# Transformer layer: two FFNs, gated linear attention plus pattern-masked softmax attention

A Trainium2 kernel in raw Bass, and a series of changes to it. Each change is traced through the code, then its result is given.

The kernel runs one transformer layer on transposed activations `x`: a half-weighted FFN, a mixer of gated linear attention and eight softmax heads, a second FFN and a final norm. Weights stream as numbered units into two `raw` slots; the scalar engine rounds each into `w_hi`, the vector engine forms the remainder `w_lo`, and the tensor engine adds three products per step in a PSUM bank. The counts `w_in`, `w_round`, `w_split`, `tile_done` and `tile_out` order these stages and the reuse of slots and banks. In attention the scores run `AHEAD` = 6 row blocks in front: the vector engine masks them and takes the maximum, the scalar engine exponentiates, and the tensor engine transposes the strips against a diagonal of reciprocal sums before it weighs the values. GPSIMD prepares the angles of the rotary tables and makes some of the products and squares, and every order between engines is a written semaphore wait.

## The inputs

The reference program's inputs, by name, type and shape:

~~~text
x: float32 [1, 512, 1024]
positions: int32 [1, 512]
ffn1_norm: float32 [1, 1024]
ffn1_w1: float32 [1, 1024, 2816]
ffn1_w3: float32 [1, 1024, 2816]
ffn1_w2: float32 [1, 2816, 1024]
mix_norm: float32 [1, 1024]
w_in: float32 [1, 1024, 3088]
gla_w_a2: float32 [1, 16, 256]
gla_b_a: float32 [1, 256]
gla_out_norm: float32 [1, 512]
att_out_norm: float32 [1, 512]
w_out: float32 [1, 1024, 1024]
ffn2_norm: float32 [1, 1024]
ffn2_w1: float32 [1, 1024, 2816]
ffn2_w3: float32 [1, 1024, 2816]
ffn2_w2: float32 [1, 2816, 1024]
final_norm: float32 [1024]
~~~

## The kernel

This version passes the check below. Parts that the changes do not touch are left out, as marked.

~~~python
import math
from contextlib import ExitStack
import numpy as np
import concourse.bass as bass
from concourse import mybir
F32 = mybir.dt.float32
F32R = mybir.dt.float32r
I32 = mybir.dt.int32
U32 = mybir.dt.uint32
ALU = mybir.AluOpType
ACT = mybir.ActivationFunctionType
P = 128
D = 1024
S = 512
KC = D // P
ST = S // P
D_FF = 2816
FT = D_FF // P
PARTS = ((0, 12), (12, 22))
GLA_W, GLA_H, GLA_DV, GLA_DK, GLA_KW, GLA_RANK, CHUNK = 512, 4, 128, 64, 256, 16, 64
ATT_W, ATT_H, HD, ROT = 512, 8, 64, 16
NCH = S // CHUNK
EPS = 1e-6
THETA = 500000.0
PATTERNS = ((128, 1), (512, 4), (2048, 16))
GQ, GK, GV, GR, GA, AQ, AK, AV = 0, 256, 512, 1024, 1536, 1552, 2064, 2576
T_GQ, T_GK, T_GR, T_AQ, T_AK, T_GA = 0, 2, 4, 8, 9, 16
UP_W, A_W, V_W = 2 * D, 2 * D, 4 * S
FFN_UNITS = FT + 2 * KC
FFN_TILES = 2 * FT + 2 * KC
MIX_UNITS = 1 + 4 + 2 + 2 + 4 + 4
MIX_TILES = 1 + 16 + 8 + 8
BANK_CREDIT = 4
G_FFN1, G_MIX, G_FFN2, G_FINAL, G_GLA, G_ATT, G_BA = 0, 8, 16, 24, 32, 36, 40
N_GAINS = 42
C_ID, C_ONE, C_STRIP, C_TRI, C_SCAN, C_FREQ, C_SGN, C_EPS = 0, 128, 256, 768, 1280, 1792, 1793, 1794
N_CONST = 1795
AHEAD = 6
NORM = {0: 0, 2: 4}
MAGIC = 1.5 * 2.0 ** 23
TWO_PI = (6.28125, 0.00193500518798828125, 2 * math.pi - 6.28125 - 0.00193500518798828125)
SCORE_SCALE = HD ** -0.5
FAR = -1e30
def layer_program(nc, xT_in, positions, gains_in, up1, down1, w_proj, w_ga, w_v, w_a2, w_o, up2, down2,
                  const_in, outT):
    ctx = ExitStack()
    with ctx:
        def sb(name, shape, dt=F32, scope=ctx):
            return scope.enter_context(nc.sbuf_tensor(name, shape, dt))
        def sem(name):
            return ctx.enter_context(nc.semaphore(name))
# ... lines 52 to 79 left out
        ffn_mem = {1: ffn_memory(1)}
        mix = ExitStack()
        projT = sb("projT", [P, 17, S], F32, mix)
        v_att = sb("v_att", [P, ST, ATT_W], F32, mix)
        v_gla = sb("v_gla", [P, ST, GLA_W], F32, mix)
        gt = [[sb(f"gt{n}_{p}", [P, S], F32, mix) for p in range(2)] for n in range(3)]
        mx = sb("mx", [P, 4 * ATT_H], F32, mix)
        negm = sb("negm", [P, 4 * ATT_H], F32, mix)
        den = sb("den", [P, 4 * ATT_H], F32, mix)
        rden = sb("rden", [P, 4 * ATT_H], F32, mix)
        late = ExitStack()
        probs = [sb(f"probs{j}", [P, 10 * P], F32, late) for j in range(2)]
        probsT = [sb(f"probsT{j}", [P, ST, S], F32, late) for j in range(2)]
        NDIAG = 8
# ... lines 94 to 111 left out
        ps = [ctx.enter_context(nc.psum_tensor(f"bank{b}", [P, S], F32)) for b in range(8)]
# ... lines 113 to 149 left out
        z_out = sem("z_out")
        act_step = sem("act_step")
        log_done = sem("log_done")
        gr_done = sem("gr_done")
        s_done = sem("s_done")
        s_masked = sem("s_masked")
        negm_done = sem("negm_done")
        exp_done = sem("exp_done")
        rden_done = sem("rden_done")
        diag_done = sem("diag_done")
        pt_done = sem("pt_done")
        pt_out = sem("pt_out")
        o_done = sem("o_done")
# ... lines 163 to 182 left out
        u_done = sem("u_done")
        state_done = sem("state_done")
        og_done = sem("og_done")
        att_scaled = sem("att_scaled")
        gla_scaled = sem("gla_scaled")
        fin_done = sem("fin_done")
        stored = sem("stored")
        block = ctx.enter_context(nc.Block())
        first_squares = [sumsq, square, rstd, ffn_mem[1][2]]
        U_MIX, U_FFN2 = FFN_UNITS, FFN_UNITS + MIX_UNITS
        T_MIX, T_FFN2 = FFN_TILES, FFN_TILES + MIX_TILES
        N_UNITS = 2 * FFN_UNITS + MIX_UNITS
        def ffn_phases(u0, t0):
            out = []
            for a, b in PARTS:
# ... lines 198 to 202 left out
        def hidden(phase):
            return next(b - a for a, b in PARTS if a == phase[4])
# ... lines 205 to 212 left out
        def _(sp):
            def load(u, i, src):
                if not (isinstance(i, int) and u + 2 * i < 2):
                    sp.wait_ge(w_split, u - 1 + 2 * i)
                sp.dma_start(raw[u % 2][:, 0:src.shape[-1]], src).then_inc(w_in[u % 2], 16)
            def phase(u0, n, source):
                peeled = u0 == 0
                if peeled:
                    sp.dma_start(raw[0][:, 0:D], source(0)[:, 0:D]).then_inc(w_first, 16)
                    sp.dma_start(raw[0][:, D:UP_W], source(0)[:, D:UP_W]).then_inc(w_in[0], 16)
                    load(1, 0, source(1))
                with sp.Fori(int(peeled), n // 2) as i:
                    for j in range(2):
                        load(u0 + j, i, source(2 * i + j))
            def ffn(base, up, down):
                for kind, u0, _, n, a in ffn_phases(base, 0):
                    if kind == "up":
                        phase(u0, n, lambda f: up[f + a])
                    else:
                        phase(u0, n, lambda m: down[0 if a == 0 else 1][m])
            ffn(0, up1, down1)
            load(U_MIX, 0, w_ga)
            phase(U_MIX + 1, 4, lambda n: w_proj[n])
            phase(U_MIX + 5, 4, lambda n: w_v[n])
            phase(U_MIX + 9, 4, lambda n: w_proj[n + 4])
            phase(U_MIX + 13, 4, lambda n: w_o[n])
            ffn(U_FFN2, up2, down2)
            for m in range(0, KC, 2):
                sp.wait_ge(fin_done, m + 1)
                sp.dma_start(outT[m], x[:, m, :]).then_inc(stored, 16)
            sp.wait_ge(stored, 16 * KC)
        @block.gpsimd
        def _(pool):
            count = [0]
            def step(ins):
                count[0] += 1
                ins.then_inc(pool_step, 1)
                pool.wait_ge(pool_step, count[0])
            for m in range(KC // 2, KC):
                pool.wait_ge(x_in[m // 2], 16)
                if m == KC // 2:
                    step(nc.gpsimd.tensor_tensor(rope_s[:], x[:, m, :], x[:, m, :], ALU.mult))
                else:
                    step(nc.gpsimd.tensor_tensor(part[:], x[:, m, :], x[:, m, :], ALU.mult))
                    step(nc.gpsimd.tensor_tensor(rope_s[:], rope_s[:], part[:], ALU.add))
            pool.wait_ge(sums_done, 1)
            pool.wait_ge(pos_landed, 16)
            pool.wait_ge(const_landed, 32)
            step(nc.gpsimd.tensor_copy(ang[:], pos_i[:]))
            step(nc.gpsimd.tensor_scalar(ang[:], ang[:], const[:, C_FREQ:C_FREQ + 1], None, ALU.mult))
            for table, quarter in ((rope_s, 0.0), (rope_c, 0.25)):
                step(nc.gpsimd.tensor_scalar(turn[:], ang[:], 1 / (2 * math.pi), quarter, ALU.mult, ALU.add))
                step(nc.gpsimd.tensor_scalar(turn[:], turn[:], MAGIC, None, ALU.add))
                step(nc.gpsimd.tensor_scalar(turn[:], turn[:], -MAGIC, None, ALU.add))
                left = ang
                for c in TWO_PI:
                    step(nc.gpsimd.tensor_scalar(part[:], turn[:], c, None, ALU.mult))
                    step(nc.gpsimd.tensor_tensor(table[:], left[:], part[:], ALU.subtract))
                    left = table
                if quarter:
                    step(nc.gpsimd.tensor_scalar(table[:], table[:], math.pi / 2, None, ALU.add))
                last = nc.gpsimd.tensor_scalar(table[:], table[:], 3.1415925, -3.1415925, ALU.min, ALU.max)
                last.then_inc(ang_sin, 1)
            for n in range(2 * ST):
                pool.wait_ge(rope_scaled, 2)
                pool.wait_ge(rope_shuf, n + 1)
                t = T_AQ + n
                nc.gpsimd.tensor_tensor(projT[:, t, :], projT[:, t, :], rope_c[:], ALU.mult).then_inc(rope_cos, 1)
            pool.wait_ge(rope_done, 2 * ST)
            for n in range(3):
                pool.wait_ge(o_out, 2 * n + 2)
                o = projT[:, T_AQ + 2 * n, :]
                if n == 0:
                    nc.gpsimd.tensor_tensor(rope_s[:], o, o, ALU.mult).then_inc(att_squares, 1)
                else:
                    pool.wait_ge(att_squares, n)
                    step(nc.gpsimd.tensor_tensor(rope_c[:], o, o, ALU.mult))
                    nc.gpsimd.tensor_tensor(rope_s[:], rope_s[:], rope_c[:], ALU.add).then_inc(att_squares, 1)
        @block.scalar
        def _(act):
            def split(u, i, size):
                act.wait_ge(w_in[u % 2], 16 * (u // 2 + 1) + 16 * i)
                nc.scalar.activation(w_hi[u % 2][:, 0:size], raw[u % 2][:, 0:size], ACT.Copy).then_inc(w_round, 1)
            def split_next(u, i, tiles):
                if isinstance(i, int):
                    u, i = u + 2 * i, 0
                if u + 2 < N_UNITS:
                    act.wait_ge(tile_done, tiles)
                    split(u + 2, i, unit_size(u + 2))
            def round_h(layer, m, col):
                nc.scalar.activation(h_hi[:, m, :], x[:, m, :], ACT.Copy,
                                     scale=gains[:, col + m, :]).then_inc(h_round, 1)
            def square_x(layer, m):
                act.wait_ge(sq_added, 9 * (layer - 1) + 1 + m)
                act.nop(nofuse=True)
                nc.scalar.activation(square[:], x[:, m, :], ACT.Square).then_inc(sq_done, 1)
            def root(n):
                act.wait_ge(sums_out, n + 1)
                nc.scalar.activation(rstd[:], rstd[:], ACT.Sqrt).then_inc(root_done, 1)
            def ffn(layer, base, tbase, g_hi, gate, prod, next_gain):
                gb = FT * (layer // 2)
                for kind, u0, t0, n, a in ffn_phases(base, tbase):
                    def up(i, j):
                        f = 2 * i + j
                        t = t0 + 2 * f
                        act.wait_ge(tile_out, BANK_CREDIT + t + 1)
                        nc.scalar.activation(gate[:], gate[:], ACT.Silu).then_inc(silu_done, 1)
                        split_next(u0 + j, i, t + 2)
                        act.wait_ge(g_mul, gb + a + f + 1)
                        nc.scalar.activation(g_hi[:, f, :], prod[:], ACT.Copy).then_inc(g_round, 1)
                    def down(i, j):
                        m = 2 * i + j
                        if a:
                            act.wait_ge(tile_out, BANK_CREDIT + t0 + m + 1)
                            if layer == 0:
                                round_h(1, m, next_gain)
                            square_x(layer + 1, m)
                        split_next(u0 + j, i, t0 + m + 1)
                    step = up if kind == "up" else down
                    if kind == "up" and a == 0:
                        root(NORM[layer])
                    if kind == "down" and a and layer == 2:
                        nc.scalar.activation(credit[:], credit[:], ACT.Sqrt)
                    with act.Fori(0, n // 2 - 1) as i:
                        for j in range(2):
                            step(i, j)
                    for j in range(2):
                        step(n // 2 - 1, j)
            act.dma_start(gains[:].rearrange("p n a -> p (n a)"), gains_in).then_inc(gains_in_sem, 16)
            for j in range(4):
                act.dma_start(x[:, 2 * j:2 * j + 2, :],
                              xT_in[2 * j:2 * j + 2].rearrange("c p s -> p c s")).then_inc(x_in[j], 16)
            act.dma_start(const[:], const_in).then_inc(const_landed, 16)
            act.dma_start(wa2[:], w_a2).then_inc(const_landed, 16)
            act.dma_start(pos_i[:], positions.partition_broadcast(P)).then_inc(pos_landed, 16)
            act.wait_ge(w_first, 16)
            nc.scalar.activation(w_hi[0][:, 0:D], raw[0][:, 0:D], ACT.Copy).then_inc(first_round, 1)
            act.wait_ge(gains_in_sem, 16)
            for m in range(KC):
                act.wait_ge(x_in[m // 2], 16)
                round_h(0, m, G_FFN1)
            act.wait_ge(w_in[0], 16)
            nc.scalar.activation(w_hi[0][:, D:UP_W], raw[0][:, D:UP_W], ACT.Copy).then_inc(w_round, 1)
            for m, out in enumerate(first_squares):
                nc.scalar.activation(out[:], x[:, m, :], ACT.Square).then_inc(first_sq, 1)
# ... lines 358 to 365 left out
            U, T = U_MIX, T_MIX
# ... lines 367 to 403 left out
            def move_tiles(n):
                for w in range(2):
                    t = T + 17 + 2 * n + w
                    act.wait_ge(tile_done, t + 1)
                    act.wait_ge(tile_out, BANK_CREDIT + t)
                    nc.scalar.activation(projT[:, T_AQ + 2 * n + w, :], ps[2 * (n % 2) + w][:],
                                         ACT.Copy).then_inc(tile_out, 1)
            for g in range(GLA_H):
                act.wait_ge(og_done, g + 1)
                nc.scalar.activation(o_gla[g][:], ps[4 + g][:], ACT.Copy).then_inc(og_copied, 1)
                nc.scalar.activation(sq_gla[g], ps[4 + g][:], ACT.Square).then_inc(og_squared, 1)
            move_tiles(0)
            split_next(U + 9, 0, T + 19)
            for g in range(GLA_H):
                act.wait_ge(gla_sums_done, g + 1)
                nc.scalar.activation(sq_gla[g], ps[4 + g][:], ACT.Ln, bias=const[:, C_EPS:C_EPS + 1],
                                     scale=1.0 / GLA_DV).then_inc(gla_ln, 1)
            for g in range(GLA_H):
                act.wait_ge(gla_ln, g + 1)
                nc.scalar.activation(sq_gla[g], sq_gla[g], ACT.Exp, scale=-0.5).then_inc(gla_rstd, 1)
            move_tiles(1)
            split_next(U + 10, 0, T + 21)
            def exp_scores(q):
                h, i = q // 4, q % 4
                off = P * i * (i + 1) // 2
                strip = probs[h % 2][:, off:off + P * (i + 1)]
                act.wait_ge(negm_done, q + 1)
                nc.scalar.activation(strip, strip, ACT.Exp, bias=negm[:, q:q + 1],
                                     accum_out=den[:, q:q + 1]).then_inc(exp_done, 1)
            def move_probsT(h, i):
                act.wait_ge(pt_done, 4 * h + i + 1)
                if h >= 2:
                    act.wait_ge(o_done, h - 1)
                nc.scalar.activation(probsT[h % 2][:, 0:i + 1, i * P:(i + 1) * P],
                                     ps[i][:, 0:(i + 1) * P].rearrange("p (j q) -> p j q", q=P),
                                     ACT.Copy).then_inc(pt_out, 1)
            def high_concat(g):
                act.wait_ge(tile_done, T + 25)
                act.wait_ge(gla_scaled, g + 1)
                nc.scalar.activation(h_hi[:, g, :], o_gla[g][:], ACT.Copy).then_inc(h_round, 1)
            exp_scores(0)
            exp_scores(1)
            move_tiles(2)
            split_next(U + 11, 0, T + 23)
            exp_scores(2)
            exp_scores(3)
            exp_scores(4)
            move_tiles(3)
            split_next(U + 12, 0, T + 25)
            exp_scores(5)
            for h in range(ATT_H):
                for i in range(4):
                    if 4 * h + i + AHEAD < 4 * ATT_H:
                        exp_scores(4 * h + i + AHEAD)
                    move_probsT(h, i)
                if 2 <= h <= 5:
                    high_concat(h - 2)
            act.wait_ge(sums_out, 4)
            nc.scalar.activation(nrm[:, 1, :], nrm[:, 0, :], ACT.Sqrt).then_inc(root_done, 1)
            for k in range(4):
                act.wait_ge(att_scaled, k + 1)
                nc.scalar.activation(h_hi[:, 4 + k, :], projT[:, T_AQ + 2 * k, :], ACT.Copy).then_inc(h_round, 1)
            UO, TO = U + 13, T + 25
            for n in range(3):
                split_next(UO + n, 0, TO + 2 * n + 2)
                for m in (2 * n, 2 * n + 1):
                    act.wait_ge(tile_out, BANK_CREDIT + TO + m + 1)
                    square_x(2, m)
            act.wait_ge(tile_out, BANK_CREDIT + TO + 7)
            square_x(2, 6)
            for m in range(KC):
                if m < KC - 1:
                    act.wait_ge(h_free, m + 1)
                else:
                    act.wait_ge(tile_out, BANK_CREDIT + TO + 8)
                round_h(2, m, G_FFN2)
            square_x(2, 7)
            split_next(UO + 3, 0, TO + 8)
            ffn(2, U_FFN2, T_FFN2, ffn_mem[2][0], ffn_mem[2][2], ffn_mem[2][3], None)
            act.wait_ge(sums_out, 6)
            nc.scalar.activation(nrm[:, 1, :], nrm[:, 0, :], ACT.Sqrt).then_inc(root_done, 1)
            for m in range(1, KC, 2):
                act.wait_ge(fin_done, m + 1)
                act.dma_start(outT[m], x[:, m, :]).then_inc(stored, 16)
        @block.vector
        def _(dve):
            def split(u, i, size):
                dve.wait_ge(w_round, u + 1 + 2 * i)
                nc.vector.tensor_tensor(w_lo[u % 2][:, 0:size], raw[u % 2][:, 0:size],
                                        w_hi[u % 2][:, 0:size].bitcast(F32), ALU.subtract).then_inc(w_split, 1)
            def split_next(u, i):
                if isinstance(i, int):
                    u, i = u + 2 * i, 0
                if u + 2 < N_UNITS:
                    split(u + 2, i, unit_size(u + 2))
            def low_h(count, m, col):
                dve.wait_ge(h_round, count + 1)
                nc.vector.scalar_tensor_tensor(h_lo[:, m, :], x[:, m, :], gains[:, col + m, :],
                                               h_hi[:, m, :].bitcast(F32), ALU.mult, ALU.subtract).then_inc(h_ready, 1)
            def clear_sums():
                nc.vector.memset(sumsq[:], 0.0).then_inc(sq_added, 1)
            def add_square(layer, m):
                dve.wait_ge(sq_done, 8 * (layer - 1) + m + 1)
                dve.wait_ge(sq_added, 9 * (layer - 1) + m + 1)
                nc.vector.tensor_tensor(sumsq[:], sumsq[:], square[:], ALU.add).then_inc(sq_added, 1)
# ... lines 509 to 515 left out
            def ffn(layer, base, tbase, g_hi, g_lo, gate, prod, norm_diag, next_gain):
                gb = FT * (layer // 2)
                for kind, u0, t0, n, a in ffn_phases(base, tbase):
                    def up(i, j):
                        f = 2 * i + j
                        t = t0 + 2 * f
                        dve.wait_ge(tile_done, t + 1)
                        nc.vector.tensor_tensor(gate[:], ps[2 * j][:], rstd[:], ALU.mult).then_inc(tile_out, 1)
                        dve.wait_ge(tile_done, t + 2)
                        nc.vector.tensor_tensor(prod[:], ps[2 * j + 1][:], rstd[:], ALU.mult).then_inc(tile_out, 1)
                        dve.wait_ge(silu_done, gb + a + f + 1)
                        dve.wait_ge(tile_out, BANK_CREDIT + t + 2)
                        nc.vector.tensor_tensor(prod[:], prod[:], gate[:], ALU.mult).then_inc(g_mul, 1)
                        split_next(u0 + j, i)
                        dve.wait_ge(g_round, gb + a + f + 1)
                        nc.vector.tensor_tensor(g_lo[:, f, :], prod[:], g_hi[:, f, :].bitcast(F32),
                                                ALU.subtract).then_inc(g_ready, 1)
                        dve.wait_ge(g_ready, gb + a + f + 1)
                    def down(i, j):
                        m = 2 * i + j
                        dve.wait_ge(tile_done, t0 + m + 1)
                        nc.vector.scalar_tensor_tensor(x[:, m, :], ps[4 + j][:], 0.5, x[:, m, :],
                                                       ALU.mult, ALU.add).then_inc(tile_out, 1)
                        if a:
                            if layer == 0:
                                low_h(8 + m, m, next_gain)
                            add_square(layer + 1, m)
                        split_next(u0 + j, i)
                    step = up if kind == "up" else down
                    if kind == "up" and a == 0:
                        mean_square(NORM[layer], ps[6][:], D, rstd[:])
                        reciprocal_root(NORM[layer], rstd[:])
                        clear_sums()
                    with dve.Fori(0, n // 2 - 1) as i:
                        for j in range(2):
                            step(i, j)
                    for j in range(2):
                        step(n // 2 - 1, j)
            nc.vector.memset(credit[:], 0.0).then_inc(tile_out, BANK_CREDIT)
            dve.wait_ge(first_round, 1)
            nc.vector.tensor_tensor(w_lo[0][:, 0:D], raw[0][:, 0:D], w_hi[0][:, 0:D].bitcast(F32),
# ... lines 557 to 578 left out
            U, T = U_MIX, T_MIX
# ... lines 580 to 592 left out
            def rotate(n):
                t = T_AQ + n
                dve.wait_ge(tile_out, BANK_CREDIT + T + 17 + n + 1)
                if n == 0:
                    dve.wait_ge(et_done, 2)
                if n > 1:
                    dve.wait_ge(rope_done, n - 1)
                half = ROT // 2
                shuffled = (square, sumsq)[n % 2]
                nc.vector.stream_shuffle(shuffled[:], projT[:, t, :],
                                         [(c + half) % ROT if c < ROT else c for c in range(32)]).then_inc(rope_shuf, 1)
                dve.wait_ge(rope_shuf, n + 1)
                nc.vector.tensor_tensor(shuffled[:], shuffled[:], rope_s[:], ALU.mult).then_inc(rope_sin, 1)
            def rotated(n):
                t = T_AQ + n
                dve.wait_ge(rope_sin, n + 1)
                dve.wait_ge(rope_cos, n + 1)
                nc.vector.tensor_tensor(projT[:, t, :], projT[:, t, :], (square, sumsq)[n % 2][:],
                                        ALU.add).then_inc(rope_done, 1)
            def rotate_pair(n):
                rotate(2 * n)
                rotate(2 * n + 1)
                rotated(2 * n)
                rotated(2 * n + 1)
            def mask_scores(q):
                h, i = q // 4, q % 4
                off, width = P * i * (i + 1) // 2, P * (i + 1)
                dve.wait_ge(s_done, q + 1)
                if h >= 2:
                    dve.wait_ge(pt_done, 4 * (h - 2) + i + 1)
                nc.vector.tensor_tensor_reduce(out=probs[h % 2][:, off:off + width], in0=ps[4 + i % 2][:, 0:width],
                                               in1=const[:, C_STRIP + S - width:C_STRIP + S],
                                               scale=SCORE_SCALE, scalar=-3e38, op0=ALU.add, op1=ALU.max,
                                               accum_out=mx[:, q:q + 1]).then_inc(s_masked, 1)
                dve.wait_ge(s_masked, q + 1)
                nc.vector.tensor_scalar(negm[:, q:q + 1], mx[:, q:q + 1], -1.0, None, ALU.mult).then_inc(negm_done, 1)
            def scaled_identity(q):
                dve.wait_ge(exp_done, q + 1)
                nc.vector.reciprocal(rden[:, q:q + 1], den[:, q:q + 1]).then_inc(rden_done, 1)
                dve.wait_ge(rden_done, q + 1)
                if q >= NDIAG:
                    dve.wait_ge(pt_done, q - NDIAG + 1)
                nc.vector.tensor_scalar(diag[:, q % NDIAG, :], ident, rden[:, q:q + 1], None,
                                        ALU.mult).then_inc(diag_done, 1)
            def move_out(h):
                r = HD * (h % 2)
                dve.wait_ge(o_done, h + 1)
                nc.vector.tensor_copy(projT[r:r + HD, T_AQ + 2 * (h // 2), :], ps[6 + h % 2][r:r + HD, :]).then_inc(o_out, 1)
# ... lines 641 to 671 left out
                        else:
                            dve.wait_ge(state_done, 2 * c + p - 1)
                            ins = nc.vector.scalar_tensor_tensor(
                                state[p][:, c + 1, :], state[p][:, c, :],
                                gt[0][p][:, c * CHUNK + CHUNK - 1:c * CHUNK + CHUNK], u, ALU.mult, ALU.add)
                        ins.then_inc(state_done, 1)
            def gla_scaled_output(g):
                o = o_gla[g][:]
                dve.wait_ge(gla_rstd, g + 1)
                dve.wait_ge(og_copied, g + 1)
                nc.vector.tensor_tensor(o, o, sq_gla[g], ALU.mult).then_inc(gla_half, 1)
                dve.wait_ge(gla_half, g + 1)
                nc.vector.scalar_tensor_tensor(o, o, gains[:, G_GLA + g, :], projT[:, T_GR + g, :],
                                               ALU.mult, ALU.mult).then_inc(gla_scaled, 1)
            def low_concat(pos, k, tile):
                dve.wait_ge(h_round, 16 + pos + 1)
                nc.vector.tensor_tensor(h_lo[:, k, :], tile, h_hi[:, k, :].bitcast(F32), ALU.subtract).then_inc(h_ready, 1)
            def narrow_norm(n, k, bank, width, diags):
                v, y, z = nrm[:, 0, :], nrm[:, 1, :], nrm[:, 2, :]
                mean_square(n, ps[bank][:, 0:ST], width, v)
                reciprocal_root(n, y)
                chain(nc.vector.tensor_tensor(z, y, y, ALU.mult))
                chain(nc.vector.scalar_tensor_tensor(z, z, -0.5, v, ALU.mult, ALU.mult))
                chain(nc.vector.scalar_tensor_tensor(y, z, 1.5, y, ALU.add, ALU.mult))
                for t in range(ST):
                    last = nc.vector.tensor_scalar(diags[:, t, :], ident, y[:, t:t + 1], None, ALU.mult)
                    last.then_inc(norm_diag_done, 1)
            for g in range(GLA_H):
                nc.vector.memset(att_g[g][:], 0.0).then_inc(dve_step, 1)
# ... lines 701 to 742 left out
            scaled_identity(1)
            scaled_identity(2)
            rotate_pair(2)
            mask_scores(4)
            scaled_identity(3)
            mask_scores(5)
            split_next(U + 12, 0)
            scaled_identity(4)
            for h in range(ATT_H):
                for i in range(4):
                    q = 4 * h + i + AHEAD
                    if q < 4 * ATT_H:
                        mask_scores(q)
                    if q - 1 < 4 * ATT_H:
                        scaled_identity(q - 1)
                if h == 1:
                    rotate_pair(3)
                if h:
                    move_out(h - 1)
                if 2 <= h <= 5:
                    gla_scaled_output(h - 2)
                if 3 <= h <= 6:
                    low_concat(h - 3, h - 3, o_gla[h - 3][:])
            move_out(ATT_H - 1)
            o = projT[:, T_AQ + 6, :]
            dve.wait_ge(o_out, ATT_H)
            chain(nc.vector.tensor_tensor(square[:], o, o, ALU.mult))
            dve.wait_ge(att_squares, 3)
            nc.vector.tensor_tensor(rope_s[:], rope_s[:], square[:], ALU.add).then_inc(att_squares, 1)
            dve.wait_ge(pt_done, 4 * ATT_H)
            narrow_norm(3, 0, 4, ATT_W, diag)
            for k in range(4):
                dve.wait_ge(rstd_wide, 1)
                o = projT[:, T_AQ + 2 * k, :]
                nc.vector.scalar_tensor_tensor(o, o, gains[:, G_ATT + k, :], ps[5][:],
# ... lines 778 to 782 left out
            UO, TO = U + 13, T + 25
            for m in range(KC):
# ... lines 785 to 787 left out
                dve.wait_ge(tile_done, TO + m + 1)
                nc.vector.tensor_tensor(x[:, m, :], x[:, m, :], ps[m % 4][:], ALU.add).then_inc(tile_out, 1)
                if m == KC - 1:
                    low_h(24 + m, m, G_FFN2)
                if m % 2 and m < KC - 1:
                    split_next(UO + m // 2, 0)
                add_square(2, m)
            split_next(UO + 3, 0)
            ffn(2, U_FFN2, T_FFN2, *ffn_mem[2], None)
            narrow_norm(5, 1, 7, D, ffn_mem[2][4])
            dve.wait_ge(rstd_wide, 2)
            for m in range(KC):
                nc.vector.scalar_tensor_tensor(x[:, m, :], x[:, m, :], gains[:, G_FINAL + m, :], ps[6][:],
                                               ALU.mult, ALU.mult).then_inc(fin_done, 1)
        @block.tensor
        def _(pe):
            def product(out, a_hi, a_lo, b_hi, b_lo, first, last):
                nc.tensor.matmul(out, a_hi, b_hi, start=first, stop=False)
                nc.tensor.matmul(out, a_hi, b_lo, start=False, stop=False)
                return nc.tensor.matmul(out, a_lo, b_hi, start=False, stop=last)
            def tile_of(slot, w, bank, order=range(KC), wait=None, base=0, hidden_g=None):
                m_hi, m_lo = hidden_g or (h_hi, h_lo)
                for pos, k in enumerate(order):
                    if wait is not None:
                        pe.wait_ge(wait, base + pos + 1)
                    col = (w * KC + k) * P if hidden_g is None else k * P
                    last = product(ps[bank][:], w_hi[slot][:, col:col + P], w_lo[slot][:, col:col + P],
                                   m_hi[:, k, :], m_lo[:, k, :], pos == 0, pos == len(order) - 1)
                last.then_inc(tile_done, 1)
            def channel_sums(n, bank, squares):
                nc.tensor.matmul(ps[bank][:], ones, squares, start=True, stop=True).then_inc(sums_done, 1)
            def ffn(layer, base, tbase, g_hi, g_lo, gate, prod, norm_diag):
                gb = FT * (layer // 2)
                for kind, u0, t0, n, a in ffn_phases(base, tbase):
                    def up(i, j, first=False):
                        if first and layer == 0:
                            pe.wait_ge(first_split, 1)
                        else:
                            pe.wait_ge(w_split, u0 + j + 1 + 2 * i)
                        for w in range(2):
                            if w and first and layer == 0:
                                pe.wait_ge(w_split, 1)
                            t = t0 + 4 * i + 2 * j + w
                            pe.wait_ge(tile_out, t + BANK_CREDIT - 3)
                            tile_of((u0 + j) % 2, w, 2 * j + w, wait=h_ready if first and w == 0 else None,
                                    base=12 * layer)
                        if first and layer == 0:
                            pe.wait_ge(const_landed, 32)
                            pe.wait_ge(first_sum, KC // 2 - 1)
                            nc.tensor.matmul(ps[6][:], ones, sumsq[:], start=True, stop=False)
                            pe.wait_ge(pool_step, KC - 1)
                            nc.tensor.matmul(ps[6][:], ones, rope_s[:], start=False, stop=True).then_inc(sums_done, 1)
                        elif first:
                            pe.wait_ge(sq_added, 9 * layer)
                            pe.wait_ge(tile_out, BANK_CREDIT + t0)
                            channel_sums(NORM[layer], 6, sumsq[:])
                    def down(i, j, first=False):
                        t = t0 + 2 * i + j
                        pe.wait_ge(w_split, u0 + j + 1 + 2 * i)
                        pe.wait_ge(tile_out, t + BANK_CREDIT - 1)
                        tile_of((u0 + j) % 2, 0, 4 + j, order=range(parts[a]), wait=g_ready if first else None,
                                base=gb + a, hidden_g=(g_hi, g_lo))
                    step = up if kind == "up" else down
                    step(0, 0, first=kind == "down" or a == 0)
                    step(0, 1)
                    with pe.Fori(1, n // 2) as i:
                        for j in range(2):
                            step(i, j)
            parts = {a: b - a for a, b in PARTS}
            ffn(0, 0, 0, *ffn_mem[1])
            pe.wait_ge(w_split, U_MIX + 1)
            pe.wait_ge(tile_out, BANK_CREDIT + T_MIX - 1)
            tile_of(U_MIX % 2, 0, 4, wait=h_ready, base=8)
            pe.wait_ge(sq_added, 9)
# ... lines 862 to 866 left out
            U, T = U_MIX, T_MIX
# ... lines 868 to 962 left out
            def transpose_probs(h, i):
                q = 4 * h + i
                off = P * i * (i + 1) // 2
                pe.wait_ge(diag_done, q + 1)
                if h:
                    pe.wait_ge(pt_out, q - 3)
                else:
                    pe.wait_ge(tile_out, BANK_CREDIT + T + (23 if i < 2 else 25))
                for j in range(i + 1):
                    last = nc.tensor.matmul(ps[i][:, j * P:(j + 1) * P], probs[h % 2][:, off + j * P:off + (j + 1) * P],
                                            diag[:, q % NDIAG, :], start=True, stop=True)
                last.then_inc(pt_done, 1)
            def weigh_values(h):
                r = HD * (h % 2)
                pe.wait_ge(pt_out, 4 * h + 4)
                if h >= 2:
                    pe.wait_ge(o_out, h - 1)
                else:
                    pe.wait_ge(gla_ln, 4)
                for j in range(ST):
                    last = nc.tensor.matmul(ps[6 + h % 2][r:r + HD, j * P:S], v_att[:, j, h * HD:(h + 1) * HD],
                                            probsT[h % 2][:, j, j * P:S], start=j == 0, stop=j == ST - 1)
                last.then_inc(o_done, 1)
# ... lines 986 to 993 left out
            scores(0, 3)
            pe.wait_ge(w_split, U + 13)
            pe.wait_ge(tile_out, BANK_CREDIT + T + 21)
            tile_of((U + 12) % 2, 0, 2)
            scores(1, 0)
# ... lines 999 to 1002 left out
                    q = 4 * h + i + AHEAD
                    if q < 4 * ATT_H:
                        scores(q // 4, q % 4)
                    transpose_probs(h, i)
                    if i == 1 and h:
                        weigh_values(h - 1)
            weigh_values(ATT_H - 1)
            UO, TO = U + 13, T + 25
            def token_sums(bank, squares):
                for t in range(ST):
                    last = nc.tensor.matmul(ps[bank][:, t:t + 1], squares[:, t * P:(t + 1) * P], ones[:, 0:1],
                                            start=True, stop=True)
                last.then_inc(sums_done, 1)
            def spread(n, bank, diags):
                pe.wait_ge(norm_diag_done, ST * (n + 1))
                for t in range(ST):
                    last = nc.tensor.matmul(ps[bank][:, t * P:(t + 1) * P], ones, diags[:, t, :], start=True, stop=True)
                last.then_inc(rstd_wide, 1)
            def half_tile(m, chunks, first, last_of_tile, wait_base=None):
                w, slot = m % 2, (UO + m // 2) % 2
                for k in chunks:
                    if wait_base is not None:
                        pe.wait_ge(h_ready, wait_base + k + 1)
                    col = (w * KC + k) * P
                    ins = product(ps[m % 4][:], w_hi[slot][:, col:col + P], w_lo[slot][:, col:col + P],
                                  h_hi[:, k, :], h_lo[:, k, :], first and k == chunks[0],
                                  last_of_tile and k == chunks[-1])
                    if m == KC - 1 and k < KC - 1:
                        ins.then_inc(h_free, 1)
                if last_of_tile:
                    ins.then_inc(tile_done, 1)
            pe.wait_ge(w_split, UO + 2)
            for m in range(4):
                pe.wait_ge(pt_out, 4 * ATT_H)
                half_tile(m, range(4), True, False, 16 if m == 0 else None)
                if m == 0:
                    pe.wait_ge(att_squares, 4)
                    pe.wait_ge(s_masked, 4 * ATT_H)
                    token_sums(4, rope_s[:])
                if m == 2:
                    spread(0, 5, diag)
            for m in range(4):
                half_tile(m, range(4, 8), False, True, 16 if m == 0 else None)
            for m in range(4, KC):
                pe.wait_ge(w_split, UO + m // 2 + 1)
                pe.wait_ge(tile_out, BANK_CREDIT + TO + m - 3)
                half_tile(m, range(KC), True, True)
            ffn(2, U_FFN2, T_FFN2, *ffn_mem[2])
            pe.wait_ge(sq_added, 27)
            token_sums(7, sumsq[:])
            spread(1, 6, ffn_mem[2][4])
def _constants():
    c = np.zeros((P, N_CONST), np.float32)
    row = np.arange(P)
    c[:, C_ID:C_ID + P] = np.eye(P)
    c[:, C_ONE:C_ONE + P] = 1.0
    dist = (S - P + row)[:, None] - np.arange(S)[None, :]
    seen = sum(((dist >= 0) & (dist % d == 0) & (dist // d <= w // d)).astype(np.float64) for w, d in PATTERNS)
    c[:, C_STRIP:C_STRIP + S] = np.where(seen > 0, np.log(np.maximum(seen, 1)) / SCORE_SCALE, FAR)
    tri = (row[:, None] // CHUNK == row[None, :] // CHUNK) & (row[:, None] <= row[None, :])
    c[:, C_TRI:C_TRI + S] = np.tile(tri, (1, ST))
    c[:, C_SCAN:C_SCAN + S] = (np.arange(S) % CHUNK != 0)[None, :]
    dim = row % HD
    freq = np.float32(THETA) ** (-np.arange(0, ROT, 2, dtype=np.float32) / np.float32(ROT))
    c[:, C_FREQ] = np.where(dim < ROT, freq[dim % (ROT // 2)], 0.0)
    c[:, C_EPS] = EPS
    c[:, C_SGN] = np.where(dim < ROT // 2, -1.0, np.where(dim < ROT, 1.0, 0.0))
    return c
def _blocks(w, width=P):
    k, n = w.shape
    return w.reshape(k // P, P, n // width, width).transpose(2, 1, 0, 3).reshape(n // width, P, k // P * width)
def kernel(x, positions, ffn1_norm, ffn1_w1, ffn1_w3, ffn1_w2, mix_norm, w_in, gla_w_a2, gla_b_a, gla_out_norm,
# ... lines 1075 to 1077 left out
    def col(v):
        return np.asarray(v).reshape(-1, P).T
    def ffn(w1, w3, w2):
        up = np.concatenate([_blocks(np.asarray(w1)[0]), _blocks(np.asarray(w3)[0])], axis=2)
        w2 = np.asarray(w2)[0]
        return up, [_blocks(w2[a * P:b * P]) for a, b in PARTS]
    def pairs(b):
        n, p, w = b.shape
        return b.reshape(n // 2, 2, p, w).transpose(0, 2, 1, 3).reshape(n // 2, p, 2 * w)
    def values(w):
        return w.reshape(2, 4, P, S).transpose(0, 2, 1, 3).reshape(2, P, 4 * S)
# ... lines 1089 to 1109 left out
    ap = {k: nc.dram_tensor("in_" + k, v.shape, mybir.dt.from_np(v.dtype), kind="ExternalInput").ap() for k, v in arrays.items()}
    outT = nc.dram_tensor("outT", (KC, P, S), F32, kind="ExternalOutput").ap()
# ... lines 1112 to 1117 left out
~~~

## The check

Each version is built for the chip and then run in the instruction-level simulator with its race detector on. The run must end, and the outputs must be finite and agree with the reference within bounds. A version can fail by a data race (a PSUM bank conflict among them), a semaphore race, a deadlock, NaN or inf, wrong values, a read of memory that it has not written, or a refusal by the build. The simulator fills memory that was never written with NaN and refuses most reads of bytes that still belong to an earlier tile.

## Change 1, to the kernel above

~~~diff
--- before.py
+++ after.py
@@ -219,8 +219,14 @@
                 peeled = u0 == 0
                 if peeled:
                     sp.dma_start(raw[0][:, 0:D], source(0)[:, 0:D]).then_inc(w_first, 16)
+                    for j in range(4):
+                        sp.dma_start(x[:, 2 * j:2 * j + 2, :],
+                                     xT_in[2 * j:2 * j + 2].rearrange("c p s -> p c s")).then_inc(x_in[j], 16)
                     sp.dma_start(raw[0][:, D:UP_W], source(0)[:, D:UP_W]).then_inc(w_in[0], 16)
                     load(1, 0, source(1))
+                    sp.dma_start(const[:], const_in).then_inc(const_landed, 16)
+                    sp.dma_start(wa2[:], w_a2).then_inc(const_landed, 16)
+                    sp.dma_start(pos_i[:], positions.partition_broadcast(P)).then_inc(pos_landed, 16)
                 with sp.Fori(int(peeled), n // 2) as i:
                     for j in range(2):
                         load(u0 + j, i, source(2 * i + j))
@@ -339,12 +345,6 @@
                     for j in range(2):
                         step(n // 2 - 1, j)
             act.dma_start(gains[:].rearrange("p n a -> p (n a)"), gains_in).then_inc(gains_in_sem, 16)
-            for j in range(4):
-                act.dma_start(x[:, 2 * j:2 * j + 2, :],
-                              xT_in[2 * j:2 * j + 2].rearrange("c p s -> p c s")).then_inc(x_in[j], 16)
-            act.dma_start(const[:], const_in).then_inc(const_landed, 16)
-            act.dma_start(wa2[:], w_a2).then_inc(const_landed, 16)
-            act.dma_start(pos_i[:], positions.partition_broadcast(P)).then_inc(pos_landed, 16)
             act.wait_ge(w_first, 16)
             nc.scalar.activation(w_hi[0][:, 0:D], raw[0][:, 0:D], ACT.Copy).then_inc(first_round, 1)
             act.wait_ge(gains_in_sem, 16)
@@ -675,11 +675,13 @@
                                 state[p][:, c + 1, :], state[p][:, c, :],
                                 gt[0][p][:, c * CHUNK + CHUNK - 1:c * CHUNK + CHUNK], u, ALU.mult, ALU.add)
                         ins.then_inc(state_done, 1)
-            def gla_scaled_output(g):
+            def gla_head_norm(g):
                 o = o_gla[g][:]
                 dve.wait_ge(gla_rstd, g + 1)
                 dve.wait_ge(og_copied, g + 1)
                 nc.vector.tensor_tensor(o, o, sq_gla[g], ALU.mult).then_inc(gla_half, 1)
+            def gla_gated_output(g):
+                o = o_gla[g][:]
                 dve.wait_ge(gla_half, g + 1)
                 nc.vector.scalar_tensor_tensor(o, o, gains[:, G_GLA + g, :], projT[:, T_GR + g, :],
                                                ALU.mult, ALU.mult).then_inc(gla_scaled, 1)
@@ -746,23 +748,27 @@
             mask_scores(4)
             scaled_identity(3)
             mask_scores(5)
-            split_next(U + 12, 0)
-            scaled_identity(4)
             for h in range(ATT_H):
                 for i in range(4):
                     q = 4 * h + i + AHEAD
                     if q < 4 * ATT_H:
                         mask_scores(q)
-                    if q - 1 < 4 * ATT_H:
-                        scaled_identity(q - 1)
-                if h == 1:
-                    rotate_pair(3)
-                if h:
-                    move_out(h - 1)
-                if 2 <= h <= 5:
-                    gla_scaled_output(h - 2)
-                if 3 <= h <= 6:
-                    low_concat(h - 3, h - 3, o_gla[h - 3][:])
+                    if q - 2 < 4 * ATT_H:
+                        scaled_identity(q - 2)
+                    if h == 1 and i < 2:
+                        rotate(6 + i)
+                    elif h == 1:
+                        rotated(4 + i)
+                    if i == 2 and h:
+                        move_out(h - 1)
+                    if i == 0 and 2 <= h <= 5:
+                        gla_head_norm(h - 2)
+                    if i == 1 and 2 <= h <= 5:
+                        gla_gated_output(h - 2)
+                    if i == 3 and 3 <= h <= 6:
+                        low_concat(h - 3, h - 3, o_gla[h - 3][:])
+                if h == 0:
+                    split_next(U + 12, 0)
             move_out(ATT_H - 1)
             o = projT[:, T_AQ + 6, :]
             dve.wait_ge(o_out, ATT_H)
~~~

The change issues the `x`, `const`, `wa2` and `pos_i` loads from the sync engine, and reorders the vector engine's attention loop, with `scaled_identity` one step later and `split_next(U + 12, 0)` after the first head. Two things are to be checked: whether every wait among `scaled_identity`, `transpose_probs`, `weigh_values` and `move_out` can be met, and whether `x_in`, `const_landed` and `pos_landed` still cover each reader.

Let n = 4h + i. At step n the vector engine issues `scaled_identity(q - 2)`, block n + 4, so `diag_done` reaches n + 5 while `transpose_probs` at step n asks n + 1. That `scaled_identity` waits for exp n + 4, which the scalar engine issues at its step n - 2, behind `move_probsT` of n - 3, whose diagonal already exists. Its slot wait asks `pt_done` n - 3. `weigh_values(h - 1)` at i == 1 needs `pt_out` 4h and `o_out` h - 2, both from earlier heads; `move_out(h - 1)` at i == 2 needs that product. `w_round` 53 comes from a scalar copy queued ahead of `exp_scores(5)`, which head 0 already needs. `rotated(7)` stands at step 7, and the scores of head 6 are issued at step 18. None of these waits points forward.

The moved loads keep their increments: 16 on each `x_in[j]`, 16 + 16 on `const_landed`, 16 on `pos_landed`. They stand in the `peeled` branch, before any `w_split` wait. `round_h` is behind `x_in` 16, GPSIMD behind all three, the tensor engine behind `const_landed` 32. The Trainium skill's page "DMA: Bandwidth & Descriptors" says the full increment means landed data, whichever queue issues.

Verdict: it passes the check.

Result: the version passed the check.

## Change 2, on top of change 1

This one passes the check and is taken as given; some later changes start from it.

~~~diff
--- before.py
+++ after.py
@@ -153,7 +153,6 @@
         gr_done = sem("gr_done")
         s_done = sem("s_done")
         s_masked = sem("s_masked")
-        negm_done = sem("negm_done")
         exp_done = sem("exp_done")
         rden_done = sem("rden_done")
         diag_done = sem("diag_done")
@@ -427,8 +426,8 @@
                 h, i = q // 4, q % 4
                 off = P * i * (i + 1) // 2
                 strip = probs[h % 2][:, off:off + P * (i + 1)]
-                act.wait_ge(negm_done, q + 1)
-                nc.scalar.activation(strip, strip, ACT.Exp, bias=negm[:, q:q + 1],
+                act.wait_ge(s_masked, q + 1)
+                nc.scalar.activation(strip, strip, ACT.Exp, bias=negm[:, q:q + 1], scale=-1.0,
                                      accum_out=den[:, q:q + 1]).then_inc(exp_done, 1)
             def move_probsT(h, i):
                 act.wait_ge(pt_done, 4 * h + i + 1)
@@ -448,14 +447,15 @@
             exp_scores(2)
             exp_scores(3)
             exp_scores(4)
+            exp_scores(5)
             move_tiles(3)
-            split_next(U + 12, 0, T + 25)
-            exp_scores(5)
             for h in range(ATT_H):
                 for i in range(4):
                     if 4 * h + i + AHEAD < 4 * ATT_H:
                         exp_scores(4 * h + i + AHEAD)
                     move_probsT(h, i)
+                if h == ATT_H - 2:
+                    split_next(U + 12, 0, T + 25)
                 if 2 <= h <= 5:
                     high_concat(h - 2)
             act.wait_ge(sums_out, 4)
@@ -539,7 +539,8 @@
                         if a:
                             if layer == 0:
                                 low_h(8 + m, m, next_gain)
-                            add_square(layer + 1, m)
+                            if not (layer == 2 and isinstance(i, int) and m == KC - 1):
+                                add_square(layer + 1, m)
                         split_next(u0 + j, i)
                     step = up if kind == "up" else down
                     if kind == "up" and a == 0:
@@ -622,10 +623,8 @@
                     dve.wait_ge(pt_done, 4 * (h - 2) + i + 1)
                 nc.vector.tensor_tensor_reduce(out=probs[h % 2][:, off:off + width], in0=ps[4 + i % 2][:, 0:width],
                                                in1=const[:, C_STRIP + S - width:C_STRIP + S],
-                                               scale=SCORE_SCALE, scalar=-3e38, op0=ALU.add, op1=ALU.max,
-                                               accum_out=mx[:, q:q + 1]).then_inc(s_masked, 1)
-                dve.wait_ge(s_masked, q + 1)
-                nc.vector.tensor_scalar(negm[:, q:q + 1], mx[:, q:q + 1], -1.0, None, ALU.mult).then_inc(negm_done, 1)
+                                               scale=-SCORE_SCALE, scalar=3e38, op0=ALU.add, op1=ALU.min,
+                                               accum_out=negm[:, q:q + 1]).then_inc(s_masked, 1)
             def scaled_identity(q):
                 dve.wait_ge(exp_done, q + 1)
                 nc.vector.reciprocal(rden[:, q:q + 1], den[:, q:q + 1]).then_inc(rden_done, 1)
@@ -767,7 +766,7 @@
                         gla_gated_output(h - 2)
                     if i == 3 and 3 <= h <= 6:
                         low_concat(h - 3, h - 3, o_gla[h - 3][:])
-                if h == 0:
+                if h == ATT_H - 2:
                     split_next(U + 12, 0)
             move_out(ATT_H - 1)
             o = projT[:, T_AQ + 6, :]
@@ -1012,7 +1011,6 @@
                     transpose_probs(h, i)
                     if i == 1 and h:
                         weigh_values(h - 1)
-            weigh_values(ATT_H - 1)
             UO, TO = U + 13, T + 25
             def token_sums(bank, squares):
                 for t in range(ST):
@@ -1037,13 +1035,14 @@
                         ins.then_inc(h_free, 1)
                 if last_of_tile:
                     ins.then_inc(tile_done, 1)
-            pe.wait_ge(w_split, UO + 2)
             for m in range(4):
-                pe.wait_ge(pt_out, 4 * ATT_H)
+                pe.wait_ge(w_split, UO + m // 2 + 1)
+                pe.wait_ge(pt_out, 4 * ATT_H - 3 + m)
                 half_tile(m, range(4), True, False, 16 if m == 0 else None)
                 if m == 0:
+                    weigh_values(ATT_H - 1)
+                if m == 1:
                     pe.wait_ge(att_squares, 4)
-                    pe.wait_ge(s_masked, 4 * ATT_H)
                     token_sums(4, rope_s[:])
                 if m == 2:
                     spread(0, 5, diag)
@@ -1054,8 +1053,13 @@
                 pe.wait_ge(tile_out, BANK_CREDIT + TO + m - 3)
                 half_tile(m, range(KC), True, True)
             ffn(2, U_FFN2, T_FFN2, *ffn_mem[2])
-            pe.wait_ge(sq_added, 27)
-            token_sums(7, sumsq[:])
+            pe.wait_ge(sq_added, 9 * 2 + KC)
+            pe.wait_ge(sq_done, 8 * 3)
+            for t in range(ST):
+                tok = slice(t * P, (t + 1) * P)
+                nc.tensor.matmul(ps[7][:, t:t + 1], sumsq[:, tok], ones[:, 0:1], start=True, stop=False)
+                last = nc.tensor.matmul(ps[7][:, t:t + 1], square[:, tok], ones[:, 0:1], start=False, stop=True)
+            last.then_inc(sums_done, 1)
             spread(1, 6, ffn_mem[2][4])
 def _constants():
     c = np.zeros((P, N_CONST), np.float32)
~~~

## Change 3, on top of change 2

~~~diff
--- before.py
+++ after.py
@@ -83,7 +83,6 @@
         v_att = sb("v_att", [P, ST, ATT_W], F32, mix)
         v_gla = sb("v_gla", [P, ST, GLA_W], F32, mix)
         gt = [[sb(f"gt{n}_{p}", [P, S], F32, mix) for p in range(2)] for n in range(3)]
-        mx = sb("mx", [P, 4 * ATT_H], F32, mix)
         negm = sb("negm", [P, 4 * ATT_H], F32, mix)
         den = sb("den", [P, 4 * ATT_H], F32, mix)
         rden = sb("rden", [P, 4 * ATT_H], F32, mix)
@@ -185,6 +184,8 @@
         att_scaled = sem("att_scaled")
         gla_scaled = sem("gla_scaled")
         fin_done = sem("fin_done")
+        fin_pool = sem("fin_pool")
+        gain_applied = sem("gain_applied")
         stored = sem("stored")
         block = ctx.enter_context(nc.Block())
         first_squares = [sumsq, square, rstd, ffn_mem[1][2]]
@@ -243,7 +244,7 @@
             phase(U_MIX + 13, 4, lambda n: w_o[n])
             ffn(U_FFN2, up2, down2)
             for m in range(0, KC, 2):
-                sp.wait_ge(fin_done, m + 1)
+                sp.wait_ge(*((fin_done, m + 1) if m < KC - 2 else (fin_pool, 1)))
                 sp.dma_start(outT[m], x[:, m, :]).then_inc(stored, 16)
             sp.wait_ge(stored, 16 * KC)
         @block.gpsimd
@@ -293,6 +294,9 @@
                     pool.wait_ge(att_squares, n)
                     step(nc.gpsimd.tensor_tensor(rope_c[:], o, o, ALU.mult))
                     nc.gpsimd.tensor_tensor(rope_s[:], rope_s[:], rope_c[:], ALU.add).then_inc(att_squares, 1)
+            for m in range(KC - 2, KC):
+                pool.wait_ge(gain_applied, 3)
+                nc.gpsimd.tensor_tensor(x[:, m, :], x[:, m, :], rstd[:], ALU.mult).then_inc(fin_pool, 1)
         @block.scalar
         def _(act):
             def split(u, i, size):
@@ -482,8 +486,14 @@
             ffn(2, U_FFN2, T_FFN2, ffn_mem[2][0], ffn_mem[2][2], ffn_mem[2][3], None)
             act.wait_ge(sums_out, 6)
             nc.scalar.activation(nrm[:, 1, :], nrm[:, 0, :], ACT.Sqrt).then_inc(root_done, 1)
+            for m in range(KC - 2, KC):
+                act.wait_ge(sq_done, 8 * 3)
+                nc.scalar.activation(x[:, m, :], x[:, m, :], ACT.Copy,
+                                     scale=gains[:, G_FINAL + m, :]).then_inc(gain_applied, 1)
+            act.wait_ge(rstd_wide, 2)
+            nc.scalar.activation(rstd[:], ps[6][:], ACT.Copy).then_inc(gain_applied, 1)
             for m in range(1, KC, 2):
-                act.wait_ge(fin_done, m + 1)
+                act.wait_ge(*((fin_done, m + 1) if m < KC - 2 else (fin_pool, 2)))
                 act.dma_start(outT[m], x[:, m, :]).then_inc(stored, 16)
         @block.vector
         def _(dve):
@@ -801,7 +811,7 @@
             ffn(2, U_FFN2, T_FFN2, *ffn_mem[2], None)
             narrow_norm(5, 1, 7, D, ffn_mem[2][4])
             dve.wait_ge(rstd_wide, 2)
-            for m in range(KC):
+            for m in range(KC - 2):
                 nc.vector.scalar_tensor_tensor(x[:, m, :], x[:, m, :], gains[:, G_FINAL + m, :], ps[6][:],
                                                ALU.mult, ALU.mult).then_inc(fin_done, 1)
         @block.tensor
@@ -836,16 +846,16 @@
                             pe.wait_ge(tile_out, t + BANK_CREDIT - 3)
                             tile_of((u0 + j) % 2, w, 2 * j + w, wait=h_ready if first and w == 0 else None,
                                     base=12 * layer)
+                            if first and w == 0 and layer:
+                                pe.wait_ge(sq_added, 9 * layer)
+                                pe.wait_ge(tile_out, BANK_CREDIT + t0)
+                                channel_sums(NORM[layer], 6, sumsq[:])
                         if first and layer == 0:
                             pe.wait_ge(const_landed, 32)
                             pe.wait_ge(first_sum, KC // 2 - 1)
                             nc.tensor.matmul(ps[6][:], ones, sumsq[:], start=True, stop=False)
                             pe.wait_ge(pool_step, KC - 1)
                             nc.tensor.matmul(ps[6][:], ones, rope_s[:], start=False, stop=True).then_inc(sums_done, 1)
-                        elif first:
-                            pe.wait_ge(sq_added, 9 * layer)
-                            pe.wait_ge(tile_out, BANK_CREDIT + t0)
-                            channel_sums(NORM[layer], 6, sumsq[:])
                     def down(i, j, first=False):
                         t = t0 + 2 * i + j
                         pe.wait_ge(w_split, u0 + j + 1 + 2 * i)
~~~

The change drops `mx`, moves the last two chunks of the final norm to the scalar engine and GPSIMD through a copy of `ps[6]` in `rstd`, and issues `channel_sums` earlier. Two things are to be checked: whether the scalar and vector engines' accesses to `ps[6]` are kept apart, and whether `channel_sums` between the two up tiles finds `sumsq` complete and bank 6 free.

`spread(1, 6, ffn_mem[2][4])` fills `ps[6]` and raises `rstd_wide` to 2, and two engines wait for that same count. The vector engine then runs six `scalar_tensor_tensor` instructions, m = 0 to 5, each reading all 128 partitions of `ps[6]`. The scalar engine copies `ps[6]` into `rstd`. Before that copy it has waited for `sums_out` 6, `sq_done` 24 and `rstd_wide` 2; `fin_done`, which counts the multiplies, is awaited only behind it, and the multiplies wait on nothing from the copy. Both engines can read bank 6 in the same cycle. The Trainium skill's page "PSUM — Partial Sum Buffer" says two engines on one bank and quadrant collide, reads against reads included, with corrupted data and an error status, so the fault is real on a chip as well.

`add_square(2, 7)` waits for `sq_added` 17 and makes it 18, which is `9 * layer`. The up tiles fill banks 0 to 3, and `att_squares` 4 already followed `move_out(6)`, so `channel_sums` is in order. The unordered reads of `ps[6]` remain.

Verdict: it fails with a data race.

Result: the version failed with a data race.

~~~text
PsumBankConflict: PSUM bank conflict (core 0): Activation READ(bank6) and the earlier DVE READ(bank6) both use PSUM bank 6, partitions 0-31, and nothing orders them: the earlier instruction is DVE instruction #631 and engine Activation is only synchronized with DVE instructions through #625. Two engines may not access one 2048-byte PSUM bank within the same 32-partition quadrant at the same time, reads included and whether or not their bytes overlap (here partitions 0-127 on DVE and 0-127 on Activation): the bank is one single-ported RAM per partition and the hardware does not arbitrate. On trn2 the NEFF runs to completion and NRT reports TRAINIUM_NC_ERROR_TYPE_PSUM_COLLISION (NRT_EXEC_COMPLETED_WITH_ERR, code 1004), a colliding read can return corrupted data and a colliding Activation or DVE write is mostly dropped; measured for every pairing of a PE write, an Activation read or write and a DVE read or write in one block, clean across quadrants and across banks. Order the two with a semaphore wait, or put them on different banks. (neuron-cc's scheduler fences such pairs, in a pass concourse does not run; Tile serializes the accesses to each PSUM bank.)
[cut]
~~~

## Change 4, on top of change 2

~~~diff
--- before.py
+++ after.py
@@ -83,7 +83,6 @@
         v_att = sb("v_att", [P, ST, ATT_W], F32, mix)
         v_gla = sb("v_gla", [P, ST, GLA_W], F32, mix)
         gt = [[sb(f"gt{n}_{p}", [P, S], F32, mix) for p in range(2)] for n in range(3)]
-        mx = sb("mx", [P, 4 * ATT_H], F32, mix)
         negm = sb("negm", [P, 4 * ATT_H], F32, mix)
         den = sb("den", [P, 4 * ATT_H], F32, mix)
         rden = sb("rden", [P, 4 * ATT_H], F32, mix)
@@ -447,15 +446,14 @@
             exp_scores(2)
             exp_scores(3)
             exp_scores(4)
+            move_tiles(3)
+            split_next(U + 12, 0, T + 25)
             exp_scores(5)
-            move_tiles(3)
             for h in range(ATT_H):
                 for i in range(4):
                     if 4 * h + i + AHEAD < 4 * ATT_H:
                         exp_scores(4 * h + i + AHEAD)
                     move_probsT(h, i)
-                if h == ATT_H - 2:
-                    split_next(U + 12, 0, T + 25)
                 if 2 <= h <= 5:
                     high_concat(h - 2)
             act.wait_ge(sums_out, 4)
~~~

The change drops `mx` and moves the scalar engine's `split_next(U + 12, 0, T + 25)` and `move_tiles(3)` ahead of `exp_scores(5)`, leaving the vector engine's split late in the head loop. Two things are to be checked: whether the `tile_done` and `w_in` waits can be met before `exp_scores(5)` runs, and whether `raw` and `w_hi` keep that unit until the vector engine's `split` reads them.

Ahead of `exp_scores(5)` the scalar engine now asks `tile_done` T + 25 and, for unit 52, `w_in[0]` 16 * 27 = 432. `exp_scores(5)` supplies `exp_done` 6, which leads through `scaled_identity(5)` to `transpose_probs(1, 1)`. `transpose_probs(0, 2)` is earlier in the tensor queue and waits for the move of the tile counted T + 25, so that tile is issued earlier still. The load of unit 52 asks `w_split` 51, the split of unit 50; the vector engine runs it before `scaled_identity(1)`. Neither wait needs `exp_scores(5)`.

The scalar copy takes `w_round` to 53, and the vector split after head 6 waits for 53. Until it runs, `raw[0]` stays: the load of unit 54 asks `w_split` 53, which that split raises. `w_hi[0]` stays too: its next write, unit 54, asks `tile_done` TO + 4, and the tensor engine starts tiles 2 and 3 only at `w_split` 53. `mask_scores` accumulates into `negm`, so no printed line reads `mx`.

Verdict: it passes the check.

Result: the version passed the check.

## Change 5, to the kernel above

~~~diff
--- before.py
+++ after.py
@@ -427,8 +427,8 @@
                 h, i = q // 4, q % 4
                 off = P * i * (i + 1) // 2
                 strip = probs[h % 2][:, off:off + P * (i + 1)]
-                act.wait_ge(negm_done, q + 1)
-                nc.scalar.activation(strip, strip, ACT.Exp, bias=negm[:, q:q + 1],
+                act.wait_ge(s_masked, q + 1)
+                nc.scalar.activation(strip, strip, ACT.Exp, bias=negm[:, q:q + 1], scale=-1.0,
                                      accum_out=den[:, q:q + 1]).then_inc(exp_done, 1)
             def move_probsT(h, i):
                 act.wait_ge(pt_done, 4 * h + i + 1)
@@ -448,14 +448,15 @@
             exp_scores(2)
             exp_scores(3)
             exp_scores(4)
+            exp_scores(5)
             move_tiles(3)
-            split_next(U + 12, 0, T + 25)
-            exp_scores(5)
             for h in range(ATT_H):
                 for i in range(4):
                     if 4 * h + i + AHEAD < 4 * ATT_H:
                         exp_scores(4 * h + i + AHEAD)
                     move_probsT(h, i)
+                if h == ATT_H - 2:
+                    split_next(U + 12, 0, T + 25)
                 if 2 <= h <= 5:
                     high_concat(h - 2)
             act.wait_ge(sums_out, 4)
~~~

The change makes `exp_scores` wait on `s_masked` and use `scale=-1.0`, and moves the scalar engine's `split_next(U + 12, 0, T + 25)` into the head loop, leaving the vector engine's code as it was. Two things are to be checked: whether `probs` and `negm` have the sign and completion that `exp_scores` assumes, and whether the vector engine's `w_round` wait before `scaled_identity(4)` can be met.

`mask_scores` runs two instructions. The first writes scaled scores, not negated, to `probs` and their maximum to `mx`, and raises `s_masked` to q + 1. The second waits for that count, writes `negm[:, q:q + 1]` and raises `negm_done`. `exp_scores` now waits for `s_masked` q + 1 as well, so one increment releases the vector engine's write of `negm` and the scalar engine's read of it as `bias`. No wait orders the two, and at q = 0 the read can take a column not yet written. The sign is wrong too: `scale=-1.0` on strips that are not negated gives exp(-s - max).

The vector engine's `split_next(U + 12, 0)` waits for `w_round` 53 before `scaled_identity(4)`. The scalar copy that supplies it now follows head 6. In head 0 the scalar engine needs `s_masked` 7 for `exp_scores(6)`, and `mask_scores(6)` is queued behind that `w_round` wait, so this circle would deadlock. `exp_scores(0)` is ahead of it in the scalar queue, as `mask_scores(0)` is on the vector side, so the race on `negm` is met first.

Verdict: it fails with a data race.

Result: the version failed with a data race.

~~~text
RaceCondition: Single-core race (core 0)
READ(negm) without proper synchronization with prior op WRITE(negm) which is DVE instruction #253, but this READ is only synchronized with DVE instructions through #252.
Prior Instruction I-1937 : DVE TensorScalarPtr wait:S[s_masked]>=1 out=[dt.float32@negm_set:[[32, 128], [1, 1]]] in=[dt.float32@mx_set:[[32, 128], [1, 1]], -1] op0=AluOpType.mult reverse0=False op1=AluOpType.bypass reverse1=False apply_transpose=False is_tensor_scalar_addr=False is_scalar_tensor_tensor=False is_tensor_tensor_scan=False negate_second_output=False  update:S[negm_done]++1
[cut]
~~~
